# A change to a kernel

A Trainium2 kernel in Tile. Each change is traced through the code before it is run; then its result is given, and at the end why.

## The inputs

From the reference program:

~~~python
D_MODEL = 1024
BATCH = 1
SEQ = 256
DEPTH = 2
GRID_W = 64
CTX_LEN = 256
GLA_HEADS = 4
GLA_DK = 64
GLA_DV = 128
GLA_RANK = 16
GLA_TAU = 16.0
GLA_CHUNK = 64
GQA_HEADS = 8
GQA_KV_HEADS = 2
GQA_HD = 64
Q_BLOCK = 128
ROPE_THETA = 10000.0
SSD_HEADS = 12
SSD_HD = 64
SSD_GROUPS = 2
SSD_HPG = SSD_HEADS // SSD_GROUPS
SSD_STATE = 128
SSD_CONV = 5
SSD_CHUNK = 64
FNET_GROUPS = 4
FNET_GC = 64
N_EXPERTS = 16
N_EXPERT_GROUPS = 4
EXPERTS_PER_GROUP = N_EXPERTS // N_EXPERT_GROUPS
TOP_K = 2
D_EXPERT = 768
MOE_BLOCK = 256
GLA_QK = GLA_HEADS * GLA_DK
GLA_V = GLA_HEADS * GLA_DV
GQA_Q = GQA_HEADS * GQA_HD
GQA_KV = GQA_KV_HEADS * GQA_HD
EVEN_SPLITS = (GLA_QK, GLA_QK, GLA_V, GLA_V, GLA_RANK, GLA_RANK, GQA_Q, GQA_KV, GQA_KV)
EVEN_IN = sum(EVEN_SPLITS)
EVEN_OUT = GLA_V + GQA_Q
SSD_INNER = SSD_HEADS * SSD_HD
SSD_BC = SSD_GROUPS * SSD_STATE
SSD_CONV_CH = SSD_INNER + 2 * SSD_BC
FNET_W = FNET_GROUPS * FNET_GC
ODD_IN = sum(ODD_SPLITS)
ODD_OUT = SSD_INNER + FNET_W
~~~

The reference program's inputs, by name, type and shape:

~~~text
x: float32 [1, 256, 1024]
c: float32 [1, 1024]
ctx: float32 [1, 256, 1024]
c_ctx: float32 [1024]
ada_w: float32 [2, 1024, 6144]
ada_b: float32 [2, 6144]
ln_g: float32 [2, 2, 1024]
ln_b: float32 [2, 2, 1024]
ev_w_in: float32 [1, 1024, 2336]
ev_w_o: float32 [1, 1024, 1024]
gla_w_decay: float32 [1, 2, 16, 256]
gla_b_decay: float32 [1, 2, 256]
gla_norm_g: float32 [1, 128]
gqa_q_norm_g: float32 [1, 64]
gqa_k_norm_g: float32 [1, 64]
od_w_in: float32 [1, 1024, 2328]
od_w_o: float32 [1, 1024, 1024]
ssd_conv_w: float32 [1, 5, 1280]
ssd_conv_b: float32 [1, 1280]
ssd_dt_bias: float32 [1, 2, 12]
ssd_a_log: float32 [1, 2, 12]
ssd_d: float32 [1, 12]
ssd_norm_g: float32 [1, 768]
fnet_norm_g: float32 [1, 256]
router_w: float32 [1024, 16]
router_b: float32 [16]
exp_w_gate: float32 [2, 16, 1024, 768]
exp_w_up: float32 [2, 16, 1024, 768]
exp_w_down: float32 [2, 16, 768, 1024]
~~~

## The kernel

This version passes the check below. Parts that the changes do not touch are left out, as marked.

~~~python
import math
import numpy as np
import concourse.bass as bass
import concourse.tile as tile
from concourse import bacc, bass_utils, mybir
F32 = mybir.dt.float32
F32R = mybir.dt.float32r
BF16 = mybir.dt.bfloat16
I32 = mybir.dt.int32
U8 = mybir.dt.uint8
AF = mybir.ActivationFunctionType
OP = mybir.AluOpType
# ... lines 13 to 16 left out
PSUM = bass.MemoryType.PSUM
D = 1024
KT = 8
TC = 256
T = 512
NL = 2
ALPHA = (2.0 * NL) ** 0.25
EPS = 1e-6
# ... lines 25 to 34 stand in the diff
    off = 0
    for n, w in specs:
        table[n] = (group, off, w)
        off += w
    return off
NSMALL, NCONST = {}, {}
for _g, _v in {
    '': [('c2', 256), ('adab', 96), ('lng', 32), ('lnb', 32), ('rw', 256), ('rb', 16)],
    'A': [('bdec', 4), ('wdec', 512), ('glag', 1), ('qng', 1), ('kng', 1)],
# ... lines 44 to 46 left out
for _g, _v in {
    '': [('ident', 128), ('ones', 128), ('tokid', 4), ('sum4', 16), ('iota', 512), ('tri', 128), ('upper', 16), ('thr', 4)],
    'A': [('bd64', 128), ('rot', 128), ('cos', 256), ('sin', 256), ('reset', 512), ('mf', 64), ('mb', 64)],
# ... lines 50 to 52 left out
def _fm(v):
    return np.ascontiguousarray(np.moveaxis(v.reshape(v.shape[:-1] + (-1, 128)), -1, 0)).reshape(128, -1)
def _constants():
# ... lines 56 to 76 left out
    put('cos', np.tile(np.cos(ang), (2, 1)))
    put('sin', np.tile(np.sin(ang), (2, 1)))
# ... lines 79 to 101 left out
    rs = np.zeros((128, 1024))
# ... lines 103 to 109 left out
def host_layout(a):
# ... lines 111 to 127 left out
    for di in range(2):
# ... lines 129 to 131 left out
    put('qng', np.tile(a['gqa_q_norm_g'][0], 2)[:, None])
    put('kng', np.tile(a['gqa_k_norm_g'][0], 2)[:, None])
# ... lines 134 to 139 left out
    for n, src in (('dtb', 'ssd_dt_bias'), ('alog', 'ssd_a_log')):
# ... lines 141 to 151 left out
    o['ada'] = f(w[:, :, :15].reshape(NL, 3, 5, 3, 128, 1024).transpose(0, 1, 2, 4, 3, 5)).reshape(NL, 3, 5, 128, RING)
# ... lines 153 to 161 left out
    o['evw'] = chunks(a['ev_w_in'][0], EV_GROUPS)
    wo = a['ev_w_o'][0].copy()
    wo[512:] = wo[512:][QPERM]
    o['evo'] = chunks(wo, WO_GROUPS)
    o['odw'] = chunks(a['od_w_in'][0], OD_GROUPS)
    o['odo'] = chunks(a['od_w_o'][0], WO_GROUPS)
# ... lines 168 to 170 left out
    dn = a['exp_w_down'].reshape(NL, NE, 4, 2, 3, 32, D).transpose(0, 1, 3, 2, 5, 4, 6)
    o['ed'] = f(dn).reshape(NL, NE, 2, 128, RING)
    return o
def _r(s, n):
    return np.arange(s, s + n)
_S = np.concatenate([[0], np.cumsum((256, 256, 512, 512, 16, 16, 512, 128, 128))])
# ... lines 177 to 187 stand in the diff
    np.r_[_r(2048, 24), _r(1536, 256)],
    np.r_[_r(1792, 256), _r(768, 128)],
    _r(896, 384),
    np.r_[_r(1280, 256), _r(0, 128)],
    _r(128, 384),
    np.r_[_r(512, 256), _r(2072, 128)],
    _r(2200, 128),
]
WO_GROUPS = [_r(0, 384), _r(384, 384), _r(768, 256)]
class Chunks:
    def __init__(self, core, src, groups):
        self.core, self.src, self.groups, self.got = core, src, groups, {}
    def __getitem__(self, i):
        if i not in self.got:
            off, n = KT * sum(len(g) for g in self.groups[:i]), KT * len(self.groups[i])
            s = self.core.slots.pop(0)
            t = self.core.chunks[s][:, :n]
            self.core.nc.sync.dma_start(t, self.src[:, off:off + n])
            self.got[i] = (s, t.rearrange('p (k c) -> p k c', k=KT))
        return self.got[i][1]
    def drop(self, *idx):
# ... lines 209 to 214 stand in the diff
    def tile(self, shape, dt, tag=None, bufs=1, name=None):
        n = math.prod(shape[1:])
        t = self.t[:, self.used:self.used + n]
        self.used += n
        return t if len(shape) == 2 else t.rearrange('p (a b) -> p a b', b=shape[2])
class Core:
    def __init__(self, tc, I, O, dbg=None, stop=None):
        self.tc, self.nc, self.I, self.O = tc, tc.nc, I, O
# ... lines 223 to 229 left out
    def S(self, n):
        g, o, w = SMALL[n]
        return self.sm[g][:, o:o + w]
    def C(self, n):
        g, o, w = CONST[n]
        return self.cn[g][:, o:o + w]
    def load_params(self, pool, g):
        s = pool.tile([128, NSMALL[g]], F32, name='small' + g)
        self.nc.sync.dma_start(s, self.I['small' + g])
        c = pool.tile([128, NCONST[g]], F32, name='const' + g)
        self.nc.sync.dma_start(c, self.I['const' + g])
        self.sm[g], self.cn[g] = s, c
    def area(self, tag, shape):
        o, n = 4096 * 'boax'.index(tag), math.prod(shape[1:])
        t = self.big[:, o:o + n]
        return t if len(shape) == 2 else t.rearrange('p (a b) -> p a b', b=shape[2]) if len(shape) == 3 else \
            t.rearrange('p (a b c) -> p a b c', b=shape[2], c=shape[3])
    def ps(self, name, tag='a'):
        return self.psp.tile([128, 512], F32, tag=tag, bufs={'pj': 2, 'a': 2, 'b': 4}[tag], name=name)
    def act(self, out, x, func, **kw):
        a = self.nc.scalar.activation(out, x, func, **kw)
        if self.table is not None:
            self.tc.add_manual_dep(a.ins, self.table.ins.name, NOSYNC)
            self.table = None
        self.last_act = a
        return a
# ... lines 256 to 260 left out
    def wload(self, src, n):
# ... lines 262 to 265 left out
        if i in self.held:
            self.tc.add_manual_dep(d.ins, self.gate.name, SYNC)
            self.held.discard(i)
        return t
    def mm(self, out, lhsT, rhs, start=True, stop=True):
        i = self.nc.tensor.matmul(out, lhsT, rhs, start=start, stop=stop, skip_group_check=True)
        if self.pin:
            self.tc.keep_in_program_order(i)
    def tr(self, out, x):
        i = self.nc.tensor.transpose(out, x, self.C('ident'))
        if self.pin:
            self.tc.keep_in_program_order(i)
    def run(self):
        tc, nc = self.tc, self.nc
        with tc.tile_pool(name='const', bufs=1) as cp, tc.tile_pool(name='dram', bufs=1, space=bass.MemoryType.DRAM) as self.dram, \
                tc.tile_pool(name='psum', bufs=8, space=PSUM) as self.psp:
            self.cp = cp
            self.big = cp.tile([128, 4 * 4096], F32, name='big')
            mem = cp.tile([128, R1 * RING], F32, name='ring')
            ring1 = [mem[:, i * RING:(i + 1) * RING] for i in range(R1)]
            self.ring1, self.rest = list(range(R1)), list(range(R1, R1 + R2 + max(R3)))
            self.chunks, self.slots = ring1 + [None] * len(self.rest), list(self.ring1)
            self.sm, self.cn = {}, {}
            self.load_params(cp, '')
            self.eps = cp.tile([128, 1], F32, name='eps')
# ... lines 291 to 293 left out
            self.silu(c2, c2, self.area('b', [128, 256]))
            self.sT = c2.rearrange('p (k t) -> p k t', t=32)
            mods = [cp.tile([128, 3, 16, 2], F32, name=f'mods{l}') for l in range(NL)]
            self.mraw = mods
            self.mods = [m.rearrange('p r (h k) t -> p (r h) k t', h=2) for m in mods]
            self.layer0()
# ... lines 300 to 318 stand in the diff
            if k % 2:
                nc.sync.dma_start(self.O['out'][:, k - 1:k + 1], self.acc[:, 1, k - 1:k + 1])
    def silu(self, out, x, t):
        self.act(t, x, AF.Exp, scale=-1.0)
        self.act(t, t, AF.Ln, bias=1.0)
        self.act(t, t, AF.Exp, scale=-1.0)
        self.nc.vector.tensor_tensor(out, t, x, op=OP.mult)
    def ada(self, l, r, tag='pj'):
        nc, mods = self.nc, self.mraw[l]
        adab = self.S('adab')[:, 48 * l + 16 * r:48 * l + 16 * r + 16]
        pa = self.ps(f'ada{l}_{r}', tag)
        for unit in range(16):
            k, s = divmod(unit, 2)
            if unit % 3 == 0:
                c = unit // 3
                ch = self.wload(self.I['ada'][l, r, c], RING) if c < 5 else \
                    self.wload(self.I['adat'][l, r], 1024)
            for jj in range(2):
                j = 2 * s + jj
                o = (unit % 3) * 1024 + jj * 512
                self.mm(pa[32 * j:32 * j + 32], self.sT[:, k], ch[:, o:o + 512], start=k == 0, stop=k == KT - 1)
        row = self.tp.tile([128, 512], F32, tag='newton', bufs=2, name=f'adarow{l}_{r}')
        nc.scalar.copy(row, pa)
        pt = self.ps(f'adat{l}_{r}', tag)
        for g in range(4):
            self.tr(pt[:, g * 128:(g + 1) * 128], row[:, g * 128:(g + 1) * 128])
        nc.vector.tensor_tensor(
            mods[:, r].rearrange('p (j g) t -> p j g t', g=4),
            pt.rearrange('p (g j x) -> p j g x', g=4, j=4)[:, :, :, 0:2],
            adab.rearrange('p (j g) -> p j g', g=4).unsqueeze(3).broadcast_to([128, 4, 4, 2]),
            op=OP.add)
        if r == 0:
            nc.vector.tensor_scalar(mods[:, 0, 8:16], mods[:, 0, 8:16], 1.0, None, op0=OP.add)
        if r == 2:
            nc.vector.tensor_scalar(mods[:, 2, 0:8], mods[:, 2, 0:8], 1.0, None, op0=OP.add)
# ... lines 354 to 372 stand in the diff
        for h in range(2):
            nc.gpsimd.tensor_scalar(acc[:, h], acc[:, h], ALPHA, None, op0=OP.mult)
# ... lines 375 to 399 stand in the diff
                self.store(l, 1)
        W.drop(0, 1, 2)
        self.dump(f'vT{l}', vT.rearrange('p k t -> p (k t)'))
    def apply(self, out, cf, h, keep):
        nc = self.nc
        ts = slice(h * TC, h * TC + TC)
        for f in range(KT):
            if f % 2 and h == 1:
                nc.vector.tensor_scalar(out[:, f, ts], self.acc[:, h, f], cf[:, 0, f:f + 1], cf[:, 1, f:f + 1], op0=OP.mult, op1=OP.add)
            else:
                self.act(out[:, f, ts], self.acc[:, h, f], AF.Identity, scale=cf[:, 0, f:f + 1], bias=cf[:, 1, f:f + 1])
        if keep:
            for f in range(KT):
                nc.gpsimd.tensor_scalar(self.acc[:, h, f], self.acc[:, h, f], cf[:, 2, f:f + 1], cf[:, 3, f:f + 1],
# ... lines 414 to 417 left out
    def affine(self, g, b, l, ms, mo, h, name):
        nc = self.nc
        c = self.cp.tile([128, 4, KT], F32, tag='aff', bufs=4, name='aff' + name)
        s = self.mods[l][:, ms, :, h]
        nc.vector.tensor_tensor(c[:, 0], g, s, op=OP.mult)
        nc.vector.tensor_tensor(c[:, 1], b, s, op=OP.mult)
        nc.vector.tensor_tensor(c[:, 1], c[:, 1], self.mods[l][:, mo, :, h], op=OP.add)
# ... lines 425 to 470 stand in the diff
        oT = self.area('o', [128, 8, T])
# ... lines 472 to 524 stand in the diff
        self.act(out, out, AF.Exp, scale=-0.5)
        if t is None:
            t = self.tp.tile([128, T], F32, tag='newton', bufs=2, name='newton')[:, :out.shape[-1]]
        nc.vector.scalar_tensor_tensor(t, x, EPS / scale, out, op0=OP.add, op1=OP.mult)
# ... lines 529 to 544 stand in the diff
        if di == 0:
            nc.vector.tensor_tensor_scan(cs, self.C('reset'), mn, 0.0, op0=OP.mult, op1=OP.add)
        else:
            nc.vector.tensor_tensor_scan(cs[:, ::-1], self.C('reset'), mn[:, ::-1], 0.0, op0=OP.mult, op1=OP.add)
        return cs
    def gla_masks(self):
        nc, pa = self.nc, self.pa
        self.m8 = pa.tile([128, 2, 64], U8, name='m8')
        nc.vector.tensor_copy(self.m8[:, 0], self.C('mf'))
        nc.vector.tensor_copy(self.m8[:, 1], self.C('mb'))
# ... lines 555 to 589 stand in the diff
                    hs = slice(hh * 64, hh * 64 + 64)
                    self.mm(att[hh][cp * 64:cp * 64 + 64, pr * 64:pr * 64 + 64],
                            ke[hs, n * 64:n * 64 + 64], qe[hs, n * 64:n * 64 + 64])
            for hh in range(2):
                nc.vector.copy_predicated(self.af[hh][:, di], self.m8[:, di].unsqueeze(1).broadcast_to([128, 4, 64]),
                                          att[hh][:, :TC].rearrange('p (n l) -> p n l', l=64))
# ... lines 596 to 604 stand in the diff
                    for cp in range(2):
                        c_ = slice(cp * 64, cp * 64 + 64)
# ... lines 607 to 663 stand in the diff
            for j in range(2):
                qs = slice(strm * TC + j * 128, strm * TC + j * 128 + 128)
                sc = [self.ps(f'sc{i}{strm}{j}{c}', 'b') for c in range(2)]
                for c in range(2):
                    c_ = slice(c * 64, c * 64 + 64)
                    self.mm(sc[c][:, :nk], q[c_, qs], k[c_, :nk])
                for c in range(2):
                    mx = pt.tile([128, 3], F32, tag='mx', bufs=6, name=f'mx{i}{strm}{j}{c}')
                    nc.vector.tensor_reduce(mx[:, 0:1], sc[c][:, :nk], axis=AX.X, op=OP.max)
                    nc.vector.tensor_scalar(mx[:, 0:1], mx[:, 0:1], -0.125, None, op0=OP.mult)
                    pp = pt.tile([128, T], F32, tag='ta', bufs=8, name=f'pp{i}{strm}{j}{c}')
                    self.act(pp[:, :nk], sc[c][:, :nk], AF.Exp, bias=mx[:, 0:1], scale=0.125, accum_out=mx[:, 1:2])
# ... lines 676 to 679 left out
            for c in range(2):
                x = pt.tile([128, 4, TC], F32, tag='PT', bufs=2, name=f'PT{i}{strm}{c}')
                for b2 in range(nb // 2):
                    tp = self.ps(f'tp{i}{strm}{c}{b2}', 'b')
                    for b in range(2):
                        for j in range(2):
                            self.tr(tp[:, (b * 2 + j) * 128:(b * 2 + j + 1) * 128],
                                    P[j, c][:, (2 * b2 + b) * 128:(2 * b2 + b + 1) * 128])
                    eng = nc.scalar.copy if c else nc.vector.tensor_copy
                    eng(x[:, 2 * b2:2 * b2 + 2], tp.rearrange('p (b q) -> p b q', b=2))
                PT[c] = x
            po = self.ps(f'po{i}{strm}', 'b')
# ... lines 692 to 694 left out
            nc.vector.tensor_copy(oT[:, strm * TC:(strm + 1) * TC], po[:, :TC])
    def layer1(self):
        nc, tc = self.nc, self.tc
        with tc.tile_pool(name='mixB', bufs=1) as self.pa, tc.tile_pool(name='mixBt', bufs=1) as self.pt, \
                tc.tile_pool(name='rowB', bufs=1) as self.tp:
# ... lines 700 to 712 stand in the diff
        lat = slice(TC, T)
        W = Chunks(self, self.I['odw'], OD_GROUPS)
        xb = self.area('o', [128, 8, T])
        bt = self.area('b', [128, 16, TC])
        cs, zs, oT = bt[:, 0:2], bt[:, 2:8], bt[:, 8:16]
        def proj(c, o, name, ts=slice(0, T), halves=False):
            p = self.ps(name, 'pj')
            n = ts.stop - ts.start
            m = 2 if halves else 1
            for h in range(m):
                hs = slice(h * n // m, (h + 1) * n // m)
# ... lines 724 to 729 stand in the diff
                self.mm(lp[32 * j:32 * j + 32], W[0][:, 2 * j + kk, 0:32], uT[:, 2 * j + kk], start=kk == 0, stop=kk == 1)
        lr = pt.tile([128, T], F32, tag='t', bufs=3, name='dtl')
        nc.vector.tensor_copy(lr, lp)
        tabs = self.dt_tables(lr)
        wb = self.S('convw').rearrange('p (t j) -> p t j', j=5)
        def conv(p, dst, t, n):
            p3, d3 = (v.rearrange('p (s l) -> p s l', l=TC) for v in (p, dst))
            self.act(dst, p, AF.Identity, scale=wb[:, t, 2:3], bias=self.S('convb')[:, t:t + 1])
            for j in (0, 1, 3, 4):
                s = j - 2
                o, i = (slice(-s, TC), slice(0, TC + s)) if s < 0 else (slice(0, TC - s), slice(s, TC))
                nc.vector.scalar_tensor_tensor(d3[:, :, o], p3[:, :, i], wb[:, t, j:j + 1], d3[:, :, o], op0=OP.mult, op1=OP.add)
            e = pt.tile([128, T], F32, tag='t', bufs=3, name=f'ce{t}')
            self.silu(dst, dst, e[:, :n])
        bsrc = [(0, 24), (0, 152)]
        for t in range(2):
            conv(proj(*bsrc[t], f'px{6 + t}', halves=True), xb[:, 6 + t], 6 + t, T)
        W.drop(0)
        for t in range(2):
            conv(proj(1, t * 128, f'pc{t}', lat), cs[:, t], 8 + t, TC)
        xsrc = [(1, 256), (2, 0), (2, 128), (2, 256), (3, 0), (3, 128)]
        for t in range(6):
            conv(proj(*xsrc[t], f'px{t}'), xb[:, t], t, T)
        W.drop(1, 2)
        xt = pa.tile([128, 4, 1024], F32, name='xt')
        for c in range(2):
            for b in range(4):
                p = self.ps(f'xt{b}{c}', 'b')
# ... lines 758 to 763 stand in the diff
        for i in range(6):
            c, o = [(3, 256), (4, 0), (4, 128), (4, 256), (5, 0), (5, 128)][i]
# ... lines 766 to 778 stand in the diff
    def dt_tables(self, lr):
        nc, pa, pt = self.nc, self.pa, self.pt
        zp = self.ps('dtz')
        self.mm(zp[:64], self.C('selsum'), lr)
        R = slice(0, 64)
        free = self.acc[:, 0].rearrange('p k t -> p (k t)')
        tabs = iter(range(4))
        def t(n):
            i = next(tabs)
            return free[R, i * T:(i + 1) * T]
# ... lines 789 to 791 left out
        self.act(e, zp[R], AF.Abs, bias=b)
        self.act(e, e, AF.Exp, scale=-1.0)
        self.act(e, e, AF.Ln, bias=1.0)
        nc.vector.tensor_scalar(dt, zp[R], b, 0.0, op0=OP.add, op1=OP.max)
        nc.vector.tensor_tensor(dt, dt, e, op=OP.add)
        na = pa.tile([64, 1], F32, name='na')
        self.act(na, self.S('alog')[R], AF.Exp)
        nc.vector.tensor_scalar(a, dt, na, -1.0, op0=OP.mult, op1=OP.mult)
        ms = self.C('resetB')
        for d, (o, m) in enumerate(((cum, ms[:, :T]), (suf, ms[:, T:]))):
            for g in range(2):
                r = slice(32 * g, 32 * g + 32)
# ... lines 804 to 809 left out
        tp = self.ps('dtt')
        tab = pa.tile([128, 8, 64], F32, name='tab')
        for j, (src, blk) in enumerate([(suf, 0), (suf, 1), (suf, 2), (suf, 3), (cum, 2), (cum, 3), (dt, 2), (dt, 3)]):
# ... lines 813 to 822 left out
        dec = pa.tile([128, 64], F32, name='dec')
        nc.vector.tensor_copy(dec, dp[:, :64])
        return cum, tab, dec
    def ssd_states(self, xt, tabs):
        nc, pa, pt = self.nc, self.pa, self.pt
        cum, tab, dec = tabs
        HS = []
        for d in range(2):
            hs = pa.tile([128, 2, 768], F32, name=f'hs{d}')
# ... lines 832 to 852 left out
    def ssd_heads(self, xb, xt, cs, HS, tabs, oT):
        nc, pa, pt = self.nc, self.pa, self.pt
        cum, tab, dec = tabs
# ... lines 856 to 867 left out
        for i in range(6):
            g = i // 3
            Y, Z, EP = self.ps(f'Y{i}', 'b'), self.ps(f'Z{i}', 'b'), self.ps(f'EP{i}', 'b')
            for hh in range(2):
# ... lines 872 to 884 left out
                hs = slice(hh * 64, hh * 64 + 64)
# ... lines 886 to 901 left out
    def ssd_norm(self, zs, oT):
        nc, pt = self.nc, self.pt
        for i in range(6):
            nc.vector.tensor_tensor(oT[:, i], oT[:, i], zs[:, i], op=OP.mult)
        for g in range(2):
            ms = self.ps(f'gs{g}')
            for j in range(3):
                sq = pt.tile([128, T], F32, tag='t', bufs=3, name=f'ysq{g}{j}')
                self.act(sq[:, :TC], oT[:, 3 * g + j], AF.Square)
                self.mm(ms[:, :TC], self.C('ones'), sq[:, :TC], start=j == 0, stop=j == 2)
            rs = pt.tile([128, TC], F32, tag='rs', bufs=2, name=f'yrs{g}')
# ... lines 913 to 916 left out
    def fnet(self, fp, oT):
        nc, pa, pt = self.nc, self.pa, self.pt
        sq = pt.tile([128, T], F32, tag='t', bufs=3, name='fsq')
        self.act(sq, fp, AF.Square)
        ms = pa.tile([128, 8], F32, name='fms')
        nc.vector.tensor_reduce(ms, sq.rearrange('p (g c) -> p g c', c=64), axis=AX.X, op=OP.add)
        rs = pa.tile([128, 8], F32, name='frs')
# ... lines 924 to 931 left out
        for ct in range(2):
# ... lines 933 to 935 left out
            pq = pt.tile([128, T], F32, tag='t', bufs=3, name=f'fpq{ct}')
# ... lines 937 to 947 left out
            p = self.ps(f'lp{l}{a}', 'pj')
# ... lines 949 to 956 left out
    def route(self, l, lg, nb):
        nc, pm, rp = self.nc, self.pm, self.rp
        def t(n, w=NE, dt=F32):
            return (pm if n == 'pos' else rp).tile([128, nb, w], dt, tag='r_' + n, bufs=1, name=f'r_{n}{l}')
# ... lines 961 to 963 left out
        ones, tri = self.sums[:, 0:128], self.sums[:, 128:256]
        nc.vector.tensor_copy(ones, self.C('ones'))
# ... lines 966 to 969 left out
        self.act(s, lg3, AF.Exp, scale=-1.0)
# ... lines 971 to 977 left out
        nc.vector.tensor_tensor(g4, s4.unsqueeze(3).broadcast_to([128, ng, 4, 4]), s4.unsqueeze(2).broadcast_to([128, ng, 4, 4]), op=OP.is_ge)
        nc.vector.tensor_tensor(ge, ge, self.C('upper').unsqueeze(1).broadcast_to([128, ng, 16]), op=OP.mult)
        gate = t('lost')
# ... lines 981 to 1001 left out
        nc.vector.tensor_tensor(gate, s, oh, op=OP.mult)
        nc.vector.tensor_reduce(sm[:, :, 0], gate, axis=AX.X, op=OP.add)
        nc.vector.reciprocal(sm, sm)
        nc.vector.tensor_tensor(gate, gate, sm.broadcast_to([128, nb, NE]), op=OP.mult)
# ... lines 1006 to 1020 left out
    def counts(self, l, count):
        nc, pm, rp = self.nc, self.pm, self.rp
# ... lines 1023 to 1038 left out
    def moe(self, l):
# ... lines 1040 to 1043 left out
        with tc.tile_pool(name=f'moe{l}', bufs=1) as pm:
# ... lines 1045 to 1081 left out
    def experts(self, l, nb, pm, rows, xg, zero, pos, number, aux):
# ... lines 1083 to 1097 left out
        def lists(nm, n, e0, pos, aux):
# ... lines 1099 to 1121 left out
            tg = pm.tile([128, 2, n, 2], F32, tag=f'tg{n}', bufs=bufs, name=f'tg{l}{nm}')
# ... lines 1123 to 1137 left out
        def gather(idx, i, S, e=None):
# ... lines 1139 to 1147 left out
        def features(nm, G, rv, xe, parts=(0, 1)):
# ... lines 1149 to 1203 left out
                p = self.ps(f'gu{l}{nm}{t}', 'pj' if m or t < 2 else 'b')
# ... lines 1205 to 1212 left out
                p = [self.ps(f'gu{l}{nm}{t}', 'pj') for t in range(2)]
# ... lines 1214 to 1277 left out
        for e in range(NE):
# ... lines 1279 to 1285 left out
            W = load_gu(e)
# ... lines 1287 to 1348 left out
~~~

## The check

Each version is built for the chip and then run in the instruction-level simulator with its race detector on. The run must end, and the outputs must be finite and agree with the reference within bounds. A version can fail by a data race, a semaphore race, a deadlock, NaN or inf, wrong values, a read of memory that it has not written, or a refusal by the build. The simulator fills memory that was never written with NaN and refuses most reads of bytes that still belong to an earlier tile. Tile gives a tile its slot at its first write; tiles of one tag take their slots in the order in which the code first writes them, while other ready work may be reordered; a deadlock over slots is found when the kernel is built. The race detector takes semaphore waits and drains, with what follows from them, as order. Queue order serves between TensorE's matmuls and transposes, except in the row-tile case below; on another engine it does not order a compute instruction's write after an earlier compute instruction's read, whatever the distance. It also counts as data races, when nothing orders them, two engines on one PSUM bank and 32-partition quadrant, reads included; two matmuls from different row tiles of one tiling mode into one bank and quadrant; and two Pool instructions in which different Q7 cores both read or both write the same 16 partitions, the cores being counted from each operand's start partition. A wait on an engine's compute instruction covers its earlier compute instructions. Most reads of SBUF or PSUM bytes last written under another tensor's name are refused, padding included.

## Change 1, to the kernel above

~~~diff
--- before.py
+++ after.py
@@ -25,10 +25,11 @@
 NE = 16
 DE = 768
 RING = 3072
+WMAX = 2560
 NONE = 1024.0
-R1, R2, R3 = 5, 4, (1, 3)
+R1, R2, R3 = 3, 4, (3, 5)
 EARLY = (1, 0)
-AREA_SLOTS = ((0, 3072, 6144, 9216), (4096, 1024, 7168, 10240))
+AREA_SLOTS = ((0, 3072, 6144, 9216), (1024, 4096, 7168, 10240))
 SMALL = {}
 CONST = {}
 def _cols(table, group, specs):
@@ -177,11 +178,13 @@
 _gq = _S[6] + QPERM
 EV_GROUPS = [
     np.r_[_r(_S[4], 32), _r(_S[0], 256)],
-    np.r_[_r(_S[1], 256), _r(_S[7], 128)],
-    np.r_[_r(_S[2], 256), _r(_S[8], 128)],
-    np.r_[_r(_S[2] + 256, 256), _gq[:128]],
-    _gq[128:],
-    _r(_S[3], 384),
+    _r(_S[1], 256),
+    _r(_S[2], 320),
+    np.r_[_r(_S[2] + 320, 192), _r(_S[8], 128)],
+    np.r_[_r(_S[7], 128), _gq[:128]],
+    _gq[128:384],
+    np.r_[_gq[384:], _r(_S[3], 128)],
+    _r(_S[3] + 128, 256),
     _r(_S[3] + 384, 128),
 ]
 OD_GROUPS = [
@@ -209,6 +212,10 @@
         for i in idx:
             self.core.slots.append(self.got[i][0])
             self.got[i] = None
+def together(gens):
+    gens = list(gens)
+    while gens:
+        gens = [g for g in gens if next(g, gens) is not gens]
 class Scratch:
     def __init__(self, t):
         self.t, self.used = t, 0
@@ -300,19 +307,19 @@
             if self.stop == 'moe0':
                 return
             self.act_table(LNEXP)
-            for h in range(2):
-                self.enter1(h)
+            together(self.enter1(h) for h in range(2))
             self.layer1()
             self.act_table(LNEXP)
             self.finish()
     def enter1(self, h):
         g, b = self.lnp(0, 1)
         cf = self.affine(g, b, 1, 1, 0, h, f'u1{h}')
-        self.normalize(self.acc[:, h], f'e{h}', self.area_mem(h))
+        yield from self.normalize(self.acc[:, h], f'e{h}', self.area_mem(h), 'ab'[h])
         self.apply(self.area('a', [128, KT, T]), cf, h, h == 1)
+        yield
     def finish(self):
         nc = self.nc
-        self.normalize(self.acc[:, 1], 'fin', self.area_mem(1))
+        together([self.normalize(self.acc[:, 1], 'fin', self.area_mem(1))])
         g, b = self.lnp(1, 1)
         for k in range(KT):
             nc.vector.tensor_scalar(self.acc[:, 1, k], self.acc[:, 1, k], g[:, k:k + 1], b[:, k:k + 1], op0=OP.mult, op1=OP.add)
@@ -354,19 +361,20 @@
     def layer0(self):
         nc, tc = self.nc, self.tc
         m = self.mods[0]
-        with tc.tile_pool(name='mixA', bufs=1) as self.pa, tc.tile_pool(name='mixAt', bufs=1) as self.pt, \
-                tc.tile_pool(name='rowA', bufs=1) as self.tp:
+        with tc.tile_pool(name='mixA', bufs=1) as self.pa, tc.tile_pool(name='rowA', bufs=1) as self.tp:
             uT = self.area('x', [128, KT, T])
+            self.ada(0, 0)
             for h in range(2):
                 nc.sync.dma_start(uT[:, :, h * TC:(h + 1) * TC], self.I['xT'][:, h])
-            self.ada(0, 0)
+            W = Chunks(self, self.I['evw'], EV_GROUPS)
+            W[0]
             self.load_params(self.pa, 'A')
-            for k in range(KT):
-                for h in range(2):
-                    nc.vector.tensor_scalar(uT[:, k, h * TC:(h + 1) * TC], uT[:, k, h * TC:(h + 1) * TC],
-                                            m[:, 1, k, h:h + 1], m[:, 0, k, h:h + 1], op0=OP.mult, op1=OP.add)
+            with tc.tile_pool(name='mixA1', bufs=1) as self.p1:
+                u = self.parts(uT, m)
+                oT, kv = self.even_mixer(uT, u, W)
             self.dump('uT', uT.rearrange('p k t -> p (k t)'))
-            oT = self.even_mixer(uT)
+            with tc.tile_pool(name='mixA2', bufs=1) as self.pt:
+                self.attention(oT, *kv)
             self.dump('oT', oT.rearrange('p k t -> p (k t)'))
         self.acc = acc = self.area('x', [128, 2, KT, TC])
         nc.sync.dma_start(acc, self.I['xT'])
@@ -375,25 +383,26 @@
         with tc.tile_pool(name='lists0', bufs=1) as self.pm:
             self.open_slots(0)
             with tc.tile_pool(name='lnA', bufs=1) as lp:
-                self.out_proj(0, self.I['evo'], [oT[:, i] for i in range(8)], (0, 1), self.pool_mem(lp))
+                self.out_proj(0, self.I['evo'], oT, (0, 1), lp)
             self.moe(0)
-    def out_proj(self, l, src, oT, streams, mem, base=0):
+    def out_proj(self, l, src, oT, streams, lp, base=0):
         nc = self.nc
         W = Chunks(self, src, WO_GROUPS)
         vT = self.area('a', [128, KT, T])
         self.vT = vT
         g, b = self.lnp(l, 0)
         for h in streams:
-            ts = slice(h * TC, h * TC + TC)
+            o = [lp.tile([128, KT, TC], F32R, tag=f'zo{j}', bufs=2 - (l or j), name=f'zo{j}{l}{h}') for j in range(2)]
+            for k in range(KT):
+                self.cut(o[0][:, k], o[1][:, k], oT[:, k, h * TC - base:h * TC - base + TC])
             for f in range(KT):
                 p = self.ps(f'zo{l}{h}{f}', 'pj')
-                for k in range(KT):
-                    self.mm(p[:, :TC], W[f // 3][:, k, (f % 3) * 128:(f % 3) * 128 + 128], oT[k][:, ts.start - base:ts.stop - base],
-                            start=k == 0, stop=k == KT - 1)
+                w = self.two(lp, 'zw', W[f // 3][:, :, (f % 3) * 128:(f % 3) * 128 + 128], [128, KT, 128], (2, 2 - l), f'{l}{h}{f}')
+                self.mm3(p[:, :TC], *([[y[:, k] for k in range(KT)] for y in x] for x in (w, o)))
                 nc.vector.scalar_tensor_tensor(self.acc[:, h, f], p[:, :TC], self.mods[l][:, 2, f, h:h + 1],
                                                self.acc[:, h, f], op0=OP.mult, op1=OP.add)
             cf = self.affine(g, b, l, 4, 3, h, f'v{l}{h}')
-            self.normalize(self.acc[:, h], f'm{l}{h}', mem)
+            together([self.normalize(self.acc[:, h], f'm{l}{h}', self.pool_mem(l, lp))])
             self.apply(vT, cf, h, True)
             if h == 0:
                 self.store(l, 0)
@@ -425,46 +434,79 @@
         nc.vector.tensor_scalar(c[:, 2], g, ALPHA, None, op0=OP.mult)
         nc.vector.tensor_scalar(c[:, 3], b, ALPHA, None, op0=OP.mult)
         return c
-    def normalize(self, x, name, mem):
+    def normalize(self, x, name, mem, tag='a'):
         nc = self.nc
         def colsum(src, nm):
-            p = self.ps(nm + 'p')
+            p = self.ps(nm + 'p', tag)
             for kk in range(2):
                 for j in range(4):
                     self.mm(p[32 * j:32 * j + 32, :TC], self.C('ones')[:, 0:32], src[:, 2 * j + kk], start=kk == 0, stop=kk == 1)
             s = mem('s', TC)
+            yield
             nc.vector.tensor_scalar(s, p[:, :TC], 1.0 / (32 * D), None, op0=OP.mult)
-            q = self.ps(nm + 'q')
+            q = self.ps(nm + 'q', tag)
             self.mm(q[:, :TC], self.C('ones'), s)
             return q[:, :TC]
-        mean = colsum(x, name + 'mean')
+        mean = yield from colsum(x, name + 'mean')
+        yield
         sq = mem('sq', KT * TC).rearrange('p (k t) -> p k t', k=KT)
         for k in range(0, KT, 2):
             nc.vector.tensor_tensor(x[:, k:k + 2], x[:, k:k + 2], mean.unsqueeze(1).broadcast_to([128, 2, TC]), op=OP.subtract)
             self.act(sq[:, k:k + 2], x[:, k:k + 2], AF.Square)
-        var = colsum(sq, name + 'var')
+        yield
+        var = yield from colsum(sq, name + 'var')
         rs = mem('rs', TC)
+        yield
         self.rstd(rs, var, t=mem('nt', TC))
+        yield
         for k in range(0, KT, 2):
             nc.vector.tensor_tensor(x[:, k:k + 2], x[:, k:k + 2], rs.unsqueeze(1).broadcast_to([128, 2, TC]), op=OP.mult)
-    def pool_mem(self, pool):
-        return lambda n, w: pool.tile([128, w], F32, tag='ln' + n, bufs=2, name='ln' + n)
+    def pool_mem(self, l, pool):
+        at = {'s': 3072, 'rs': 3328, 'nt': 3584} if l == 0 else {'s': 0, 'rs': 256, 'nt': 512, 'sq': 4096}
+        return lambda n, w: self.big[:, at[n]:at[n] + w] if n in at else pool.tile([128, w], F32, tag='ln' + n, name='ln' + n)
     def area_mem(self, h):
-        at = {'sq': 0, 's': 2048 + 1024 * h, 'rs': 2304 + 1024 * h, 'nt': 2560 + 1024 * h}
-        return lambda n, w: self.area('b', [128, 4096])[:, at[n]:at[n] + w]
-    def even_mixer(self, uT):
-        nc, pa, pt = self.nc, self.pa, self.pt
-        W = Chunks(self, self.I['evw'], EV_GROUPS)
-        def proj(c, o, name):
+        at = {'sq': 2048 * h, 's': 4096 + 1024 * h, 'rs': 4352 + 1024 * h, 'nt': 4608 + 1024 * h}
+        return lambda n, w: self.big[:, at[n]:at[n] + w]
+    def parts(self, uT, m):
+        nc = self.nc
+        uh, ul = (self.p1.tile([128, KT, T], F32R, name=n) for n in ('uh', 'ul'))
+        for k in range(KT):
+            nc.vector.tensor_scalar(uT[:, k, :TC], uT[:, k, :TC], m[:, 1, k, 0:1], m[:, 0, k, 0:1], op0=OP.mult, op1=OP.add)
+            self.act(uT[:, k, TC:], uT[:, k, TC:], AF.Identity, scale=m[:, 1, k, 1:2], bias=m[:, 0, k, 1:2])
+            self.act(uh[:, k], uT[:, k], AF.Copy)
+            nc.vector.tensor_tensor(ul[:, k], uT[:, k], uh[:, k].bitcast(F32), op=OP.subtract)
+        return uh, ul
+    def split(self, W, i, o=0):
+        w = W[i].shape[2] - o
+        r = [t[:, :KT * w].rearrange('p (k c) -> p k c', k=KT) for t in
+             (self.p1.tile([128, WMAX], F32R, tag=n, bufs=2, name=f'{n}{i}') for n in ('wh', 'wl'))]
+        self.cut(*r, W[i][:, :, o:])
+        W.drop(i)
+        return r
+    def cut(self, h, l, x):
+        self.act(h, x, AF.Copy)
+        self.nc.vector.tensor_tensor(l, x, h.bitcast(F32), op=OP.subtract)
+    def two(self, pool, tag, x, shape, bufs, name):
+        t = [pool.tile(shape, F32R, tag=f'{tag}{j}', bufs=bufs[j], name=f'{tag}{j}{name}') for j in range(2)]
+        self.cut(*t, x)
+        return t
+    def mm3(self, out, a, b, start=True):
+        n = 0
+        for x, y in ((0, 0), (1, 0), (0, 1)):
+            for k in range(KT):
+                self.mm(out, a[x][k], b[y][k], start=start and n == 0, stop=n == 3 * KT - 1)
+                n += 1
+    def even_mixer(self, uT, u, W):
+        nc, pa, p1 = self.nc, self.pa, self.p1
+        def proj(wp, o, name):
             p = self.ps(name, 'pj')
-            for k in range(KT):
-                self.mm(p, W[c][:, k, o:o + 128], uT[:, k], start=k == 0, stop=k == KT - 1)
+            self.mm3(p, [[w[:, k, o:o + 128] for k in range(KT)] for w in wp], [[x[:, k] for k in range(KT)] for x in u])
             return p
         lp = self.ps('lr', 'pj')
         for kk in range(2):
             for j in range(4):
                 self.mm(lp[32 * j:32 * j + 32], W[0][:, 2 * j + kk, 0:32], uT[:, 2 * j + kk], start=kk == 0, stop=kk == 1)
-        lr = pa.tile([128, T], F32, name='lr')
+        lr = p1.tile([128, T], F32, name='lr')
         nc.vector.tensor_copy(lr, lp)
         qkv = self.area('a', [128, 8, T])
         q, k_, v = qkv[:, 0:2], qkv[:, 2:4], qkv[:, 4:8]
@@ -472,53 +514,73 @@
         gl = self.area('b', [128, 8, T])
         self.cum, self.gl = gl[:, 0:4], gl[:, 4:8]
         gv = pa.tile([128, 4, 128], F32, name='gv')
-        self.gla_masks()
+        gk = pa.tile([128, T], F32, name='gk')
+        w0 = self.split(W, 0, 32)
         dec = {}
         for i in range(2):
             for di in range(2):
                 dec[di, i] = self.gla_decay(lr, di, i)
+        w1 = self.split(W, 1)
         for i in range(2):
-            p = proj(0, 32 + i * 128, f'pq{i}')
+            p = proj(w0, i * 128, f'pq{i}')
             self.act(q[:, i], p, AF.Copy, scale=0.125)
-        W.drop(0)
+        w2 = self.split(W, 2)
         for i in range(2):
-            p = proj(1, i * 128, f'pk{i}')
+            p = proj(w1, i * 128, f'pk{i}')
             nc.scalar.copy(k_[:, i], p)
-        for b in range(4):
-            p = self.ps(f'pv{b}', 'pj')
-            for c in range(2):
-                for k in range(KT):
-                    self.mm(p[:, c * 256:(c + 1) * 256], uT[:, k, b * 128:(b + 1) * 128], W[2 + c][:, k, 0:256],
-                            start=k == 0, stop=k == KT - 1)
-            nc.scalar.copy(v[:, b], p)
-        gk = self.qk_norm(proj(1, 256, 'pgk'), self.S('kng'), 'gk')
-        p = self.ps('pgv', 'pj')
-        for b in range(4):
-            for k in range(KT):
-                self.mm(p[:, b * 128:(b + 1) * 128], uT[:, k, b * 128:(b + 1) * 128], W[2][:, k, 256:384],
-                        start=k == 0, stop=k == KT - 1)
-        nc.vector.tensor_copy(gv, p.rearrange('p (b c) -> p b c', b=4))
-        gq = self.qk_norm(proj(3, 256, 'pgq0'), self.S('qng'), 'gq0')
-        W.drop(1, 2, 3)
-        for i in range(2):
-            self.gla(i, q, k_, v, dec, oT)
-        for i in range(4):
-            p = proj(5, i * 128, f'pr{i}') if i < 3 else proj(6, 0, 'pr3')
-            e = pt.tile([128, T], F32, tag='tr', name=f're{i}')
-            self.silu(e, p, e)
-            nc.vector.tensor_tensor(oT[:, i], oT[:, i], e, op=OP.mult)
-        W.drop(5, 6)
-        self.ada(0, 1, 'b')
-        for i in range(4):
-            if i:
-                gq = self.qk_norm(proj(4, (i - 1) * 128, f'pgq{i}'), self.S('qng'), f'gq{i}')
-            self.attend(gq, gk, gv, oT[:, 4 + i], i)
-            if i == 0:
-                self.ada(0, 2, 'a')
-            if i == 2:
-                self.ada(1, 0, 'a')
-        W.drop(4)
-        return oT
+        self.gla_masks()
+        w3 = self.split(W, 3)
+        for c, w in enumerate((w2, w3)):
+            for b in range(4):
+                p = self.ps(f'pv{b}{c}', 'pj')
+                self.mm3(p[:, :320], [[x[:, k, b * 128:(b + 1) * 128] for k in range(KT)] for x in u],
+                         [[x[:, k] for k in range(KT)] for x in w])
+                if c == 0:
+                    nc.scalar.copy(v[:, b, 0:320], p[:, :320])
+                else:
+                    nc.scalar.copy(v[:, b, 320:], p[:, :192])
+                    nc.vector.tensor_copy(gv[:, b], p[:, 192:320])
+            if c == 0:
+                w4 = self.split(W, 4)
+        w5 = self.split(W, 5)
+        mem = self.area('x', [128, 8, T])
+        def gq(i, w, o):
+            self.qk_norm(proj(w, o, f'pgq{i}'), self.S('qng'), oT[:, 4 + i], oT[:, 3 - i % 2], f'gq{i}')
+        def gate(i, w, o):
+            p = proj(w, o, f'pr{i}')
+            self.silu(mem[:, i], p, mem[:, i])
+        def gated(i):
+            nc.vector.tensor_tensor(oT[:, i], oT[:, i], mem[:, i], op=OP.mult)
+        S0 = self.gla_states(0, q, k_, v, dec, mem)
+        self.qk_norm(proj(w4, 0, 'pgk'), self.S('kng'), gk, oT[:, 2], 'gk')
+        gq(0, w4, 128)
+        self.gla_heads(0, S0, v, oT, mem)
+        w6 = self.split(W, 6)
+        gq(1, w5, 0)
+        gq(2, w5, 128)
+        S1 = self.gla_states(1, q, k_, v, dec, mem)
+        w7 = self.split(W, 7)
+        gq(3, w6, 0)
+        self.ada(0, 1, 'pj')
+        gate(0, w6, 128)
+        gated(0)
+        w8 = self.split(W, 8)
+        gate(1, w7, 0)
+        gated(1)
+        self.gla_heads(1, S1, v, oT, mem)
+        gate(2, w7, 128)
+        gate(3, w8, 0)
+        gated(2)
+        gated(3)
+        return oT, (gk, gv)
+    def attention(self, oT, gk, gv):
+        for strm in range(2):
+            for i in range(4):
+                self.attend(oT[:, 4 + i], gk, gv, oT[:, 4 + i], i, strm)
+                if strm == 0 and i == 2:
+                    self.ada(0, 2, 'a')
+                if strm == 1 and i == 1:
+                    self.ada(1, 0, 'a')
     def rstd(self, out, x, scale=1.0, t=None):
         nc = self.nc
         self.act(out, x, AF.Ln, bias=self.eps, scale=scale)
@@ -529,16 +591,15 @@
         nc.vector.scalar_tensor_tensor(t, t, -0.5 * scale, out, op0=OP.mult, op1=OP.mult)
         nc.vector.scalar_tensor_tensor(out, t, 1.5, out, op0=OP.add, op1=OP.mult)
     def gla_decay(self, lr, di, i):
-        nc, pt = self.nc, self.pt
+        nc = self.nc
         z = self.ps(f'z{di}{i}')
         o = di * 256 + i * 128
         self.mm(z, self.S('wdec')[:, o:o + 128], lr)
         b = self.S('bdec')[:, di * 2 + i:di * 2 + i + 1]
-        e = pt.tile([128, T], F32, tag='tg', bufs=6, name=f'ze{di}{i}')
+        e, mn = (self.gl[:, 2 * di + j] for j in range(2))
         self.act(e, z, AF.Abs, bias=b)
         self.act(e, e, AF.Exp, scale=-1.0)
         self.act(e, e, AF.Ln, bias=1.0)
-        mn = pt.tile([128, T], F32, tag='tg', bufs=6, name=f'zm{di}{i}')
         nc.vector.tensor_scalar(mn, z, b, 0.0, op0=OP.add, op1=OP.min)
         nc.vector.tensor_tensor(mn, mn, e, op=OP.subtract)
         cs = self.cum[:, di * 2 + i]
@@ -555,35 +616,29 @@
         self.af = [self.gl[:, hh].rearrange('p (d n l) -> p d n l', d=2, l=64) for hh in range(2)]
         self.abd = [self.gl[:, 2 + hh].rearrange('p (n c l) -> p n c l', n=4, l=64) for hh in range(2)]
         nc.gpsimd.memset(self.gl, 0.0)
-    def gla(self, i, q, k_, v, dec, oT):
-        nc, pt = self.nc, self.pt
+    def gla_states(self, i, q, k_, v, dec, mem):
+        nc, p1 = self.nc, self.p1
         IS = 1.0 / 16.0
-        S, QI = {}, {}
+        S = {}
         for di in range(2):
             cs = dec[di, i]
             c3 = cs.rearrange('p (n l) -> p n l', l=64)
             mid, end = (31, 63) if di == 0 else (32, 0)
-            def t(nm, tag='tg', bufs=6):
-                return pt.tile([128, T], F32, tag=tag, bufs=bufs, name=f'{nm}{di}{i}')
-            d1 = t('d1')
-            nc.vector.tensor_tensor(d1.rearrange('p (n l) -> p n l', l=64), c3,
+            qe, ke, kd = (mem[:, 3 * di + j] for j in range(3))
+            nc.vector.tensor_tensor(qe.rearrange('p (n l) -> p n l', l=64), c3,
                                     c3[:, :, mid:mid + 1].broadcast_to([128, 8, 64]), op=OP.subtract)
-            qe, ke = t('qe'), t('ke')
-            self.act(qe, d1, AF.Exp, scale=IS)
+            self.act(ke, qe, AF.Exp, scale=-IS)
+            self.act(qe, qe, AF.Exp, scale=IS)
             nc.vector.tensor_tensor(qe, qe, q[:, i], op=OP.mult)
-            self.act(ke, d1, AF.Exp, scale=-IS)
             nc.vector.tensor_tensor(ke, ke, k_[:, i], op=OP.mult)
-            d2 = t('d2')
-            nc.vector.tensor_tensor(d2.rearrange('p (n l) -> p n l', l=64), c3[:, :, end:end + 1].broadcast_to([128, 8, 64]),
+            nc.vector.tensor_tensor(kd.rearrange('p (n l) -> p n l', l=64), c3[:, :, end:end + 1].broadcast_to([128, 8, 64]),
                                     c3, op=OP.subtract)
-            kd = t('kd')
-            self.act(kd, d2, AF.Exp, scale=IS)
+            self.act(kd, kd, AF.Exp, scale=IS)
             nc.vector.tensor_tensor(kd, kd, k_[:, i], op=OP.mult)
             self.act(cs, cs, AF.Exp, scale=IS)
-            qi = t('qi', f'qi{di}', 1)
-            nc.vector.tensor_tensor(qi, cs, q[:, i], op=OP.mult)
-            QI[di] = qi
-            att = [self.ps(f'att{i}{di}{hh}') for hh in range(2)]
+            dk = p1.tile([128, 8], F32, tag=f'dk{di}', name=f'dk{di}{i}')
+            nc.vector.tensor_copy(dk, c3[:, :, end])
+            att = [self.ps(f'att{i}{di}{hh}', 'b') for hh in range(2)]
             for n in range(8):
                 cp, pr = n % 2, n // 2
                 for hh in range(2):
@@ -596,9 +651,9 @@
             kp = self.ps(f'kp{di}{i}')
             for pr in range(4):
                 self.tr(kp[:, pr * 128:(pr + 1) * 128], kd[:, pr * 128:(pr + 1) * 128])
-            kT = pt.tile([128, 4, 128], F32, tag='tg', bufs=6, name=f'kT{di}{i}')
-            nc.scalar.copy(kT, kp.rearrange('p (a b) -> p a b', a=4))
-            dsp = [self.ps(f'ds{di}{i}{cp}') for cp in range(2)]
+            nc.scalar.copy(kd, kp)
+            kT = kd.rearrange('p (a b) -> p a b', a=4)
+            dsp = [self.ps(f'ds{di}{i}{cp}', 'b') for cp in range(2)]
             for pr in range(4):
                 for hh in range(2):
                     h = 2 * i + hh
@@ -607,57 +662,54 @@
                         self.mm(dsp[cp][hh * 64:hh * 64 + 64, pr * 128:(pr + 1) * 128],
                                 kT[c_, pr, hh * 64:hh * 64 + 64], v[c_, pr, h * 128:(h + 1) * 128])
             seq = list(range(8)) if di == 0 else [3, 2, 1, 0, 7, 6, 5, 4]
-            s = pt.tile([128, 8, 128], F32, tag=f'S{di}', name=f'S{di}{i}')
+            s = p1.tile([128, 8, 128], F32, tag=f'S{di}', name=f'S{di}{i}')
             for a, b in zip(seq[:-1], seq[1:]):
                 d_ = dsp[a % 2][:, (a // 2) * 128:(a // 2) * 128 + 128]
                 if a == seq[0]:
                     nc.vector.tensor_copy(s[:, b], d_)
                 else:
-                    nc.vector.scalar_tensor_tensor(s[:, b], s[:, a], cs[:, a * 64 + end:a * 64 + end + 1], d_,
-                                                   op0=OP.mult, op1=OP.add)
-            S[di] = (s, seq[0])
+                    nc.vector.scalar_tensor_tensor(s[:, b], s[:, a], dk[:, a:a + 1], d_, op0=OP.mult, op1=OP.add)
+            nc.vector.tensor_tensor(cs, cs, q[:, i], op=OP.mult)
+            S[di] = (s, seq[0], cs)
+        return S
+    def gla_heads(self, i, S, v, oT, mem):
+        nc = self.nc
         for hh in range(2):
             h, hs = 2 * i + hh, slice(hh * 64, hh * 64 + 64)
             for cp in range(2):
                 c_ = slice(cp * 64, cp * 64 + 64)
                 nc.vector.tensor_tensor(self.abd[hh][c_, :, cp], self.af[hh][c_, 0], self.af[hh][c_, 1], op=OP.add)
-            o = self.ps(f'o{h}')
+            o = self.ps(f'o{h}', 'b')
             for pr in range(4):
                 self.mm(o[:, pr * 128:(pr + 1) * 128], v[:, pr, h * 128:(h + 1) * 128],
                         self.abd[hh][:, pr].rearrange('p a b -> p (a b)'), start=pr == 0, stop=False)
             for n in range(8):
                 ns = slice(n * 64, n * 64 + 64)
                 for di in range(2):
-                    s, first = S[di]
+                    s, first, qi = S[di]
                     if n != first:
-                        self.mm(o[:, ns], s[hs, n], QI[di][hs, ns], start=False, stop=di == 1 or n == 3)
-            sq = pt.tile([128, T], F32, tag='tg', bufs=6, name=f'osq{h}')
-            self.act(sq, o, AF.Square)
+                        self.mm(o[:, ns], s[hs, n], qi[hs, ns], start=False, stop=di == 1 or n == 3)
+            rs = mem[:, 6 + hh]
+            self.act(rs, o, AF.Square)
             pm = self.ps(f'om{h}')
-            self.mm(pm, self.C('ones'), sq)
-            rs = pt.tile([128, T], F32, tag='tg', bufs=6, name=f'ors{h}')
+            self.mm(pm, self.C('ones'), rs)
             self.rstd(rs, pm, 1.0 / 128)
             nc.vector.scalar_tensor_tensor(oT[:, h], o, self.S('glag'), rs, op0=OP.mult, op1=OP.mult)
-    def qk_norm(self, p, g, name):
+    def qk_norm(self, p, g, o, rs, name):
+        nc = self.nc
+        self.act(o, p, AF.Square)
+        ms = self.ps(name + 'ms')
+        self.mm(ms, self.C('bd64'), o)
+        self.rstd(rs, ms)
+        nc.vector.scalar_tensor_tensor(o, p, g, rs, op0=OP.mult, op1=OP.mult)
+        rp = self.ps(name + 'rot')
+        self.mm(rp[:, :TC], self.C('rot'), o[:, TC:])
+        nc.vector.tensor_tensor(rs[:, :TC], rp[:, :TC], self.C('sin'), op=OP.mult)
+        nc.vector.tensor_tensor(o[:, TC:], o[:, TC:], self.C('cos'), op=OP.mult)
+        nc.vector.tensor_tensor(o[:, TC:], o[:, TC:], rs[:, :TC], op=OP.add)
+    def attend(self, q, k, v, oT, i, strm):
         nc, pt = self.nc, self.pt
-        sq = pt.tile([128, T], F32, tag='ta', bufs=8, name=name + 'sq')
-        self.act(sq, p, AF.Square)
-        ms = self.ps(name + 'ms', 'b')
-        self.mm(ms, self.C('bd64'), sq)
-        rs = pt.tile([128, T], F32, tag='ta', bufs=8, name=name + 'rs')
-        self.rstd(rs, ms)
-        o = self.pa.tile([128, T], F32, name='gk') if name == 'gk' else pt.tile([128, T], F32, tag='ta', bufs=8, name=name)
-        nc.vector.scalar_tensor_tensor(o, p, g, rs, op0=OP.mult, op1=OP.mult)
-        rp = self.ps(name + 'rot', 'b')
-        self.mm(rp[:, :TC], self.C('rot'), o[:, TC:])
-        rt = pt.tile([128, T], F32, tag='ta', bufs=8, name=name + 'rt')[:, :TC]
-        nc.vector.tensor_tensor(rt, rp[:, :TC], self.C('sin'), op=OP.mult)
-        nc.vector.tensor_tensor(o[:, TC:], o[:, TC:], self.C('cos'), op=OP.mult)
-        nc.vector.tensor_tensor(o[:, TC:], o[:, TC:], rt, op=OP.add)
-        return o
-    def attend(self, q, k, v, oT, i):
-        nc, pt = self.nc, self.pt
-        for strm in range(2):
+        if True:
             nk = T if strm else TC
             nb = nk // 128
             P = {}
@@ -700,13 +752,12 @@
             self.load_params(self.pa, 'B')
             uT = self.area('a', [128, KT, T])
             self.dump('uT1', uT.rearrange('p k t -> p (k t)'))
-            self.ada(1, 1)
             oT = self.odd_mixer(uT)
             self.dump('oT1', oT.rearrange('p k t -> p (k t)'))
         with tc.tile_pool(name='lists1', bufs=1) as self.pm:
             self.open_slots(1)
             with tc.tile_pool(name='lnB', bufs=1) as lp:
-                self.out_proj(1, self.I['odo'], [oT[:, i] for i in range(8)], (1,), self.pool_mem(lp), TC)
+                self.out_proj(1, self.I['odo'], oT, (1,), lp, TC)
             self.moe(1)
     def odd_mixer(self, uT):
         nc, pa, pt = self.nc, self.pa, self.pt
@@ -724,6 +775,8 @@
                 for k in range(KT):
                     self.mm(p[:, hs], W[c][:, k, o:o + 128], uT[:, k, ts][:, hs], start=k == 0 and h == 0, stop=k == KT - 1)
             return p[:, :n]
+        for c in range(3):
+            W[c]
         lp = self.ps('dtp')
         for kk in range(2):
             for j in range(4):
@@ -758,6 +811,7 @@
                 for t in range(4):
                     self.tr(p[:, t * 128:(t + 1) * 128], xb[:, 4 * c + t, b * 128:(b + 1) * 128])
                 (nc.scalar.copy if b % 2 else nc.vector.tensor_copy)(xt[:, b, c * 512:(c + 1) * 512], p)
+        self.ada(1, 1)
         self.ada(1, 2)
         HS = self.ssd_states(xt, tabs)
         self.ssd_heads(xb, xt, cs, HS, tabs, oT)
@@ -766,13 +820,15 @@
             p = proj(c, o, f'pz{i}', lat)
             e = pt.tile([128, T], F32, tag='t', bufs=3, name=f'ze{i}')
             self.silu(zs[:, i], p, e[:, :TC])
+            if i in (0, 3):
+                W.drop(c)
         fp = self.ps('pf', 'pj')
         for j in range(2):
             for c, (w, o) in enumerate(((5, 256), (6, 0))):
                 for k in range(KT):
                     self.mm(fp[:, j * 256 + c * 128:j * 256 + c * 128 + 128], uT[:, k, TC + j * 128:TC + j * 128 + 128], W[w][:, k, o:o + 128],
                             start=k == 0, stop=k == KT - 1)
-        W.drop(3, 4, 5, 6)
+        W.drop(5, 6)
         self.fnet(fp, oT)
         self.ssd_norm(zs, oT)
         return oT
~~~

### Trace

1. Hunks in order.
- Constants: `R1` 5→3, `R3` (1,3)→(3,5), the `AREA_SLOTS[1]` order, new `WMAX`.
- `EV_GROUPS`: nine groups instead of seven.
- `together`, `enter1`, `finish`: normalisation becomes a generator; tags 'a' and 'b'.
- `layer0`: pools mixA, rowA, mixA1, mixA2; early `W[0]`.
- `out_proj`: F32R halves in `lp`, three-term matmuls.
- `normalize`, `pool_mem`, `area_mem`: yields, scratch in `big`.
- `parts`, `split`, `cut`, `two`, `mm3`: new helpers.
- `even_mixer`, `attention`: new order, scratch in areas x and o.
- `gla_decay`, `gla_states`, `gla_heads`, `qk_norm`, `attend`: in-place scratch, PSUM tags moved.
- Layer 1: `ada(1, 1)` moved, early chunk loads, earlier drops.

2. Group widths. New: 288, 256, 320, 320, 256, 256, 256, 256, 128 = 2336. Old: 288+4·384+384+128 = 2336. The widest is 8·320 = 2560 = `WMAX`, below `RING` 3072. Group 0 after `o=32` gives 8·256 = 2048. Columns: pq at 0 and 128 of w0; pk from w1. v is 320 from group 2 and 192 from group 3, written to `v[:, b, 0:320]` and `v[:, b, 320:]`; gv is columns 192:320 of group 3. gk is at 0 and gq0 at 128 of group 4; gq1 and gq2 in group 5; gq3 at 0 and gate 0 at 128 of group 6; gates 1 and 2 in group 7; gate 3 in group 8. All match the proj calls.

3. Ring slots, layer 0's `even_mixer`: each `split` pops one slot and drops it after the cut, so never more than one is held there, `W[0]` included. `ada(0, 1, 'pj')` comes with none held. Layer 1: `W[0..2]` pop three, which are all of ring 1 if `moe` hands ring 1 back (those lines are left out). `W.drop(0)` precedes the first use of `W[3]`; `W.drop(1, 2)` precedes `ada(1, 1)`, leaving two slots for its loads. At i=0 chunk 3 is dropped, then 4 is popped; i=3 is (4, 256), its last use, and it is dropped; 5 and 6 follow. The pop never meets an empty list on the printed lines.

4. Can the two-deep wh/wl tags deadlock? Writes: w0, w1, then pq reads w0, then w2; pk reads w1, then w3; pv c=0 reads w2, then w4; c=1 reads w3, then w5; pgk and gq0 read w4, then w6; gq1 and gq2 read w5, then w7; gq3 and gate 0 read w6, then w8; gates 1 and 2 read w7. Each third tile is written after the last read of the first. Closed.

5. `mem = self.area('x', ...)` overwrites uT. uT's last readers are the `lr` matmuls and the splits in `parts`; the projections read uh and ul in mixA1. All are earlier, and the overlap is on tracked bytes of `big`. `self.dump('uT')` comes after the overwrite, but a dump belongs to `dbg`, None by default. Area x is reloaded by `dma_start(acc, ...)` after all readers.

6. Lifetimes in mem: states use 0..5, heads use 6 and 7, gates 0..3. gate(0) and gate(1) follow states(1), whose kd is done. gate(0) writes mem[0], gated(0) multiplies oT[0], written by heads(0). The rs of `qk_norm` is oT[2] (gk), oT[3], oT[2], oT[3], oT[2] for gq0..3; heads(1) writes oT[2] and oT[3] only after gq(3). Closed.

7. `gla_decay` puts e, mn in `gl[:, 2*di+j]`. `gla_masks` memsets gl afterwards in code order, and af/abd are used only later. The diagonals of abd are rewritten and the zeros elsewhere stay. af for i=1 is written after heads(0) reads it: the call order is states 0, heads 0, states 1.

8. States: qe holds the difference, ke reads it first, then qe is exponentiated in place. kd is taken from c3 before cs is exponentiated. dk copies `c3[:, :, end]` after the exponent, 8 values, and `dk[:, a:a+1]` equals the old `cs[:, a*64+end]`. Only then is cs multiplied by q. `kT` is kd after `scalar.copy(kd, kp)`; the transposes read kd before that, a WAR that Tile tracks. S0 dies in heads(0) before S1 is written, so one slot serves.

9. PSUM. b holds att×2 and dsp×2, four slots; the next di takes att's, already read. kp and om are on 'a'; o is one b. qk_norm holds one pj and takes ms then rp on 'a'. `ada` on pj takes two in turn, after gq3's p is read. Row tiles: att is split by hh, dsp by cp, so row tiles 0 and 64 keep separate banks. In `normalize` as `enter1` calls it, stream 0 has 'a' and stream 1 'b'; mean-p, mean-q, var-p, var-q alternate over two slots, each read before reuse. No cycle.

10. `mm3` starts only at n=0 and stops at n=23 on one region of one bank. The pv output is 320 columns, below 512. Both operands are F32R, written as F32R by ScalarE Copy and VectorE subtract; the low part uses `bitcast(F32)`. The omitted product is low times low only, so values stay close to fp32. Does Vector read two PSUM tensors anywhere? `stt(o, p, g, rs)` and the glag line have one PSUM tensor each. Closed.

11. `together`: `next(g, gens)` uses the old list as the sentinel; exhausted generators leave. `colsum` returns through `yield from`. All printed callers drive the generator. enter1 scratch: sq 0..2047 and 2048..4095; s, rs, nt at 4096..4863 and 5120..5887; disjoint from each other, from a and from x. Two of four aff slots are live.

12. `pool_mem`: layer 0 uses 3072..3839, outside the first area slot 0..3071 and below oT at 4096. Layer 1 uses 0..767 and 4096..6143; oT sits at 2048..4095. cs, zs and xb are dead. Closed. `open_slots` is left out, but accesses go to byte ranges of `big`.

13. `attend(oT[:, 4+i], ..., oT[:, 4+i], i, strm)`: it reads only the query columns of its own stream and writes them after po; stream 1's queries remain. gk and gv are in mixA, still open. `ada(0,2)` and `ada(1,0)` use rowA, open. mods of `ada(1, 1)` are first used in `out_proj(1)`, after the move.

14. Space at mixA1, bytes per partition. const: 65536 + 36864 + 2752 + 3744 + 32 + 768 + 512 = 110208. mixA: 2080 + 5632 + 2048 + 2048 + 128 = 11936. rowA 4096. mixA1: 32768 + 40960 + 2048 + 8192 + 64 = 84032. Total 210272 against about 208 KiB usable by the Trainium skill's SBUF page: about 2,500 left for tiles in omitted lines. out_proj(0): 110208 + 36864 + 49152 = 196224 plus lists. out_proj(1): 110208 + 61440 + 28672 = 200320 plus lists. All fit on the printed lines; the MoE phases keep R1+R3 at 6 and 8.

15. No fault was found. The riskiest new accesses are mem over uT, closed by the projections reading uh/ul, and oT[2]/oT[3] as scratch, closed by heads(1) coming after gq(3). The remaining doubt is the margin of about 2,500 bytes of mixA1 and unseen slot handling. The forecast is a pass.

Verdict before the run: it passes the check (chance of passing: 80 in 100).

### Result

The version passed the check.

## Why change 1 passed

A near version read memory that it had not written, or went out of bounds:

~~~text
RuntimeError: Attempt to read data for sbuf tensor mods1_77 (id: 12) accessed memory that's uninitialized
~~~

From that version to this one (the hunks that bear on the fault; 8 others are left out):

~~~diff
--- before.py
+++ after.py
@@ -803,4 +812,5 @@
                     self.tr(p[:, t * 128:(t + 1) * 128], xb[:, 4 * c + t, b * 128:(b + 1) * 128])
                 (nc.scalar.copy if b % 2 else nc.vector.tensor_copy)(xt[:, b, c * 512:(c + 1) * 512], p)
+        self.ada(1, 1)
         self.ada(1, 2)
         HS = self.ssd_states(xt, tabs)
~~~

The result depends on every group of `mods[1]` being written before it is read. Call r of `ada` fills `mods[:, r]`, which `self.mods` exposes as rows 2r and 2r+1. `enter1` needs rows 1 and 0, from `ada(1, 0)`. `out_proj(1, ...)` needs row 2 for the residual and, through `affine(g, b, l, 4, 3, ...)`, rows 4 and 3. Rows 2 and 3 come only from `ada(1, 1)`.

Change 1 removes that call from `layer1` and puts it in `odd_mixer` before `self.ada(1, 2)`. There `rowB` is open for its `newton` tile, and `W.drop(1, 2)` has returned two ring slots.

The near version lacks the call in `odd_mixer`. No printed line of the diff to the passing version removes one elsewhere, and the 8 hunks left out are stated not to bear on the fault, so rows 2 and 3 were never written. The message says that a read of `mods1_77` met uninitialized memory. It names no instruction; likely it is `affine`'s read of row 3 or the residual's read of row 2. The rule, that unwritten memory may as a rule not be read, comes from the check and the message.

The scratch over `uT` holds because the projections read `uh` and `ul`, and `oT[:, 2]` and `oT[:, 3]` serve as scratch only before `gla_heads(1, ...)`.

On a chip. No chip run of this version is shown, and a pass in the simulator leaves that open.

The trace in hindsight. The forecast was right. Step 13 decided the point the near run tests: "mods of `ada(1, 1)` are first used in `out_proj(1)`, after the move".

Step 9 is false where it says the four sums of `normalize` "alternate over two slots" for both streams. Tag 'a' has 2 slots, but 'b' has 4, so in `enter1` stream 1 gives each of its four sums its own slot. The conclusion stands.

The sums of step 14 recount to 210272, 196224 and 200320 bytes. Step 3 rests on the left-out `moe` lines for the returned ring slots, step 12 on the unprinted `open_slots`, and step 14 on left-out tiles. The pass settles the doubts about the margin of mixA1 and the slots.

To carry over. When a change moves a call that fills one part of a shared table, list each row's reader and confirm that the call still stands exactly once before the first, with its pool open and ring slots free.
